# A change to a kernel

A Trainium2 kernel in Tile. Each change is traced through the code before it is run; then its result is given, and at the end why.

## The inputs

From the reference program:

~~~python
D_MODEL = 1024
BATCH = 1
SEQ = 512
DEPTH = 1
D_MIX = 2 * D_MODEL
D_POOL = D_MIX // 2
D_MLSTM = D_MIX - D_POOL
POOL_WINDOWS = (2, 4, 8, 16)
N_POOL_GROUPS = len(POOL_WINDOWS)
POOL_GROUP_DIM = D_POOL // N_POOL_GROUPS
N_HEADS = 4
HEAD_DIM = D_MLSTM // N_HEADS
QKV_BLOCK = 4
N_QKV_BLOCKS = D_MLSTM // QKV_BLOCK
CONV_WIDTH = 5
CHUNK = 128
N_DIRS = 2
EPS = 1e-6
NEG_INF = -1e30
DEPTH_2 = 2
N_MIXERS = 2
HEAD_DIM_2 = 64
ROPE_THETA = 10000.0
NORM_EPS = 1e-6
NSA_HEADS = 16
NSA_KV_HEADS = 4
CMP_LEN = 32
CMP_STRIDE = 16
CMP_HIDDEN = 256
SLC_LEN = 64
SLC_TOPK = 16
WIN_LEN = 512
FORCE_BONUS = 1e4
SLC_Q_CHUNK = 16
NSA_IN_DIM = NSA_HEADS * HEAD_DIM_2 + 6 * NSA_KV_HEADS * HEAD_DIM_2 + 3 * NSA_HEADS
SWA_HEADS = 16
SWA_KV_HEADS = 2
SWA_WINDOW = 128
SWA_IN_DIM = SWA_HEADS * HEAD_DIM_2 + 2 * SWA_KV_HEADS * HEAD_DIM_2
Q_BLOCK = 128
D_FF = 2816
CONV_WIDTH_2 = 3
N_A = (DEPTH_2 + 1) // 2
N_B = DEPTH_2 // 2
_drawn_inputs = setup_inputs
def setup_inputs(seed=0):
    out = dict(first_inputs(seed))
    for name, value in second_inputs(seed + 1).items():
        if name != "x":
            out[name + "_2"] = value
    return out
def setup_inputs(seed=0):
    import zlib
    import numpy as np
    out = dict(_drawn_inputs(seed))
    spreads = {}
    factors = {'conv_b': 3.187,
     'nsa_cmp_pe_2': 6.799,
     'nsa_gate_b_2': 3.787,
     'swa_b_qkv_2': 2.982,
     'swa_sinks_2': 59.28,
     'swa_b_o_2': 23.921,
     'ffn_conv_b_2': 3.977,
     'norm_mix_2': 6.056,
     'norm_ffn_2': 2.712,
     'norm_final_2': 7.768}
    for name, (base, spread) in spreads.items():
        noise = np.random.default_rng([zlib.crc32(name.encode()), seed]).standard_normal(out[name].shape)
        drawn = base * np.exp(spread * noise) if base else spread * noise
        out[name] = __import__('jax').numpy.asarray(drawn.astype(out[name].dtype))
    for name, factor in factors.items():
        out[name] = (out[name] * factor).astype(out[name].dtype)
    return out
~~~

## The kernel

This version passes the check below. Parts that the changes do not touch are left out, as marked.

~~~python
from contextlib import ExitStack
import numpy as np
import concourse.bacc as bacc
import concourse.bass as bass
import concourse.tile as tile
from concourse import mybir
from concourse.bass_utils import run_bass_kernel_spmd
from concourse.masks import make_identity
F32 = mybir.dt.float32
F32R = mybir.dt.float32r
BF16 = mybir.dt.bfloat16
I32 = mybir.dt.int32
AF = mybir.ActivationFunctionType
OP = mybir.AluOpType
AX = mybir.AxisListType.X
PSUM = bass.MemoryType.PSUM
D = 1024
T = 512
NT = 4
KC = 8
DFF = 2816
NF = DFF // 128
SEGS = ((0, 8), (8, 8), (16, 6))
EPS = 1e-6
NEG = -1e30
POOL_WINDOWS = (2, 4, 8, 16)
PADS = {"l0a": 8, "nsa": 16, "swa": 0, "ffn0": 16, "ffn1": 0}
class Model:
    def __init__(self, ctx, tc, a, out):
# ... lines 30 to 34 left out
        con = self.con = ctx.enter_context(tc.tile_pool(name="con", bufs=1))
        self.per = ctx.enter_context(tc.tile_pool(name="per", bufs=1))
        self.wp = ctx.enter_context(tc.tile_pool(name="wp", bufs=1))
        self.ps = ctx.enter_context(tc.tile_pool(name="ps", bufs=1, space=PSUM))
        self.H = self.per.tile([128, KC, T], F32, name="H")
        self.first_loads()
        self.ident = con.tile([128, 128], F32, name="ident")
        make_identity(nc, self.ident)
        self.identb = con.tile([128, 128], BF16, name="identb")
        make_identity(nc, self.identb)
        self.perm = con.tile([128, 128], F32, name="perm")
        for b in range(4):
            nc.gpsimd.tensor_copy(self.perm[:, 32 * b:32 * b + 32], self.ident[:, 32 * (b ^ 1):32 * (b ^ 1) + 32])
        self.ones = con.tile([128, 1], F32, name="ones")
        nc.gpsimd.memset(self.ones, 1.0)
    def first_loads(self):
        nc, a = self.nc, self.a
        vec = self.con.tile([128, a["vecs"].shape[1]], F32, name="vec")
        warm = self.con.tile([128, 1], F32, name="warm")
# ... lines 54 to 57 left out
        r = self.wp.tile([128, 1024], F32, name=self.n("wr"), tag="wr", bufs=3)
        h = self.wp.tile([128, 1024], F32R, name=self.n("wh"), tag="wh", bufs=3)
        l = self.wp.tile([128, 1024], F32R, name=self.n("wl"), tag="wl", bufs=3)
# ... lines 61 to 68 left out
    def place(self, pool, name):
        if PADS[name]:
            pool.tile([128, PADS[name]], F32, name="pad" + name)
    def v(self, name, i=0, n=1):
        o = self.voff[name][0] + i
        return self.vec[:, o:o + n]
    def n(self, s):
        self.uid += 1
        return f"{s}{self.uid}"
    def psum(self, tag, bufs, shape=(128, 512)):
        return self.ps.tile(list(shape), F32, name=self.n(tag), tag=tag, bufs=bufs)
    def mm_ps(self, shape=(128, 512)):
        return self.psum("mm", 2, shape)
    def tp_ps(self, shape=(128, 512)):
        return self.psum("tp", 2, shape)
    def s_ps(self, shape=(128, 512)):
        return self.psum("S", 3, shape)
    def o_ps(self, shape=(128, 512)):
        return self.psum("po", 1, shape)
    def wide_ps(self, shape=(128, 512)):
        self.rot_ps = (self.rot_ps + 1) % 6
        return (self.mm_ps, self.s_ps, self.s_ps, self.mm_ps, self.s_ps, self.o_ps)[self.rot_ps](shape)
    def raw(self, dram, i, cols=1024):
        r = self.wp.tile([128, 1024], F32, name=self.n("wr"), tag="wr", bufs=3)
        self.nc.sync.dma_start(r[:, :cols], dram[i])
        return r
    def unit(self, dram, i, cols=1024):
        nc = self.nc
        r = self.raw(dram, i, cols)
        h = self.wp.tile([128, 1024], F32R, name=self.n("wh"), tag="wh", bufs=3)
        l = self.wp.tile([128, 1024], F32R, name=self.n("wl"), tag="wl", bufs=3)
        nc.scalar.copy(h[:, :cols], r[:, :cols])
        (nc.gpsimd if self.wpool else nc.vector).tensor_tensor(l[:, :cols], r[:, :cols], h[:, :cols], op=OP.subtract)
        return h, l
    def mm3(self, ps, wh, wl, xh, xl, first, last):
        mm = self.nc.tensor.matmul
        mm(ps, wh, xh, start=first, stop=False)
        mm(ps, wh, xl, start=False, stop=False)
        mm(ps, wl, xh, start=False, stop=last)
    def linear(self, dram, i, xh, xl, nk=KC, m=128, wide=False, pre=None, n=T):
        wh, wl = pre or self.unit(dram, i, nk * m)
        ps = self.wide_ps() if wide else self.mm_ps()
        for k in range(nk):
            c = slice(k * m, (k + 1) * m)
            self.mm3(ps[:m, :n], wh[:, c], wl[:, c], xh[k], xl[k], k == 0, k == nk - 1)
        return ps
    def split(self, src, pool, tag, bufs, shape=(128, 512), scale=None):
        nc = self.nc
        h = pool.tile(list(shape), F32R, name=self.n(tag + "h"), tag=tag + "h", bufs=bufs)
        l = pool.tile(list(shape), F32R, name=self.n(tag + "l"), tag=tag + "l", bufs=bufs)
        self.split_into(h, l, src, scale)
        return h, l
    def split_into(self, h, l, src, scale=None):
        nc = self.nc
        if scale is None:
            nc.scalar.copy(h, src)
            nc.vector.tensor_tensor(l, src, h, op=OP.subtract)
        else:
            nc.scalar.activation(h, src, AF.Copy, scale=scale)
            nc.vector.scalar_tensor_tensor(l, src, scale, h, op0=OP.mult, op1=OP.subtract)
    def newton(self, var, n):
        nc, V = self.nc, self.nc.vector
        t = lambda s, d=F32: self.con.tile([128, n], d, name=self.n(s), tag=s, bufs=2)
        yi, y, hv, q = t("nwi", I32), t("nwy"), t("nwh"), t("nwq")
        V.tensor_single_scalar(yi, var.bitcast(I32), 1, op=OP.logical_shift_right)
        V.tensor_scalar(y.bitcast(I32), yi, -1, 0x5F3759DF, op0=OP.mult, op1=OP.add)
        V.tensor_scalar(hv, var, -0.5, None, op0=OP.mult)
        for it in range(3):
            V.tensor_tensor(q, y, y, op=OP.mult)
            V.tensor_tensor(q, q, hv, op=OP.mult)
            V.scalar_tensor_tensor(y, q, 1.5, y, op0=OP.add, op1=OP.mult)
        return y
    def newton_col(self, var):
        V = self.nc.vector
        t = lambda s, d=F32: self.con.tile([128, 1], d, name=self.n(s), tag="c" + s, bufs=2)
        yi, y, hv, q = t("nwi", I32), t("nwy"), t("nwh"), t("nwq")
        V.tensor_single_scalar(yi, var.bitcast(I32), 1, op=OP.logical_shift_right)
        V.tensor_scalar(y.bitcast(I32), yi, -1, 0x5F3759DF, op0=OP.mult, op1=OP.add)
        V.tensor_scalar(hv, var, -0.5, None, op0=OP.mult)
        for it in range(3):
            V.scalar_tensor_tensor(q, y, hv, y, op0=OP.mult, op1=OP.mult)
            V.scalar_tensor_tensor(y, q, 1.5, y, op0=OP.add, op1=OP.mult)
        return y
    def colsum(self, acc):
        ps = self.tp_ps([128, NT])
        for j in range(NT):
            self.nc.tensor.matmul(ps[:, j:j + 1], acc[:, j * 128:(j + 1) * 128], self.ones,
                                  start=True, stop=True)
        return ps
    def bcast(self, col, out):
        ps = self.tp_ps()
        for j in range(NT):
            self.nc.tensor.matmul(ps[:, j * 128:(j + 1) * 128],
                                  col[:, j:j + 1].to_broadcast([128, 128]), self.ident,
                                  start=True, stop=True)
        self.nc.scalar.copy(out, ps)
    def rstd(self, acc):
        ps = self.colsum(acc)
        var = self.con.tile([128, NT], F32, name=self.n("var"), tag="var", bufs=2)
        self.nc.vector.tensor_scalar(var, ps, 1.0 / D, EPS, op0=OP.mult, op1=OP.add)
        return self.newton(var, NT)
    def xin(self, k, gain):
        nc = self.nc
        h = self.per.tile([128, T], F32R, name=self.n("xh"), tag="xh", bufs=KC)
        l = self.per.tile([128, T], F32R, name=self.n("xl"), tag="xl", bufs=KC)
        self.split_into(h, l, self.H[:, k, :], gain)
        return h, l
    def accsq(self, k, acc, scale=None, late=2):
        nc = self.nc
        dst = self.per.tile([128, T], F32, name=self.n("sq"), tag="sq", bufs=5)
        acc = dst if k == 0 else acc
        if scale is None:
            nc.scalar.activation(dst, self.H[:, k, :], AF.Square)
        else:
            nc.scalar.activation(dst, self.H[:, k, :], AF.Square, scale=scale)
        if k:
            e = nc.vector if k >= KC - late else nc.gpsimd
            e.tensor_tensor(acc, acc, dst, op=OP.add)
        return acc
    def norm_x(self, gname):
        xs = [self.xin(k, self.v(gname, k)) for k in range(KC)]
        return [x[0] for x in xs], [x[1] for x in xs]
    def norm_y(self, late=2):
        acc = None
        for k in range(KC):
            acc = self.accsq(k, acc, late=late)
        return self.rstd(acc)
    def norm_first(self, lin, norm_y, n=3):
        pre = [lin(0)]
        y = norm_y()
        pre += [lin(i) for i in range(1, n)]
        return pre, y
    def norm_row(self, y):
        rb = self.per.tile([128, T], F32, name=self.n("rb"), tag="rb", bufs=1)
        self.bcast(y, rb)
        return rb
    def first_block(self):
        tc, nc, a = self.tc, self.nc, self.a
        V, G, S, PE = nc.vector, nc.gpsimd, nc.scalar, nc.tensor
        with ExitStack() as ctx:
            lp = ctx.enter_context(tc.tile_pool(name="l0", bufs=1))
            mxp = lp.tile([128, KC, T + 4], F32, name="mxp")
            cc = lp.tile([128, KC, T], F32, name="cc")
# ... lines 212 to 214 left out
            gp_ = l0g.enter_context(tc.tile_pool(name="l0g", bufs=1))
# ... lines 216 to 220 left out
            weff = gp_.tile([128, 16, 100], F32, name="weff")
            G.memset(weff, 0.0)
            for m in range(KC):
                ps = pre[m] if m < 2 else self.linear(a["w_in"], m, xh, xl, wide=True)
                V.tensor_tensor(mxp[:, m, 2:T + 2], ps, rb, op=OP.mult)
                acc = gp_.tile([128, T], F32, name=self.n("cv"), tag="cv", bufs=2)
# ... lines 227 to 241 left out
            with tc.tile_pool(name="l0a", bufs=1) as pp:
                self.pool_mixer(pp, xh, xl, rb)
            with tc.tile_pool(name="l0b", bufs=1) as hp:
                self.mlstm(hp, mxp, cc, xh, xl, rb)
    def fold_gates(self, gp_, weff):
        nc, a = self.nc, self.a
        V = nc.vector
        wg = gp_.tile([128, 24, 4, 16], F32, name="wg")
        co = gp_.tile([128, 24, 4], F32, name="co")
# ... lines 251 to 260 left out
    def gates(self, lp, pp, gps):
        nc = self.nc
        V, G, S, PE = nc.vector, nc.gpsimd, nc.scalar, nc.tensor
        t = lambda s, p=pp: p.tile([36, T], F32, name=s)
# ... lines 265 to 268 left out
        S.activation(ex, ex, AF.Exp, scale=-1.0)
        S.activation(ex, ex, AF.Ln, bias=1.0)
        V.scalar_tensor_tensor(lf, lf, 0.0, ex, op0=OP.min, op1=OP.subtract)
# ... lines 272 to 275 left out
        V.tensor_tensor_scan(B[fw], one(fw), lf[fw], 0.0, op0=OP.mult, op1=OP.add)
        V.tensor_tensor_scan(B[bw, ::-1], one(bw), lf[bw, ::-1], 0.0, op0=OP.mult, op1=OP.add)
        V.tensor_tensor(g, g, B, op=OP.subtract)
        V.tensor_tensor_scan(M[fw], g[fw], g[fw], 0.0, op0=OP.max, op1=OP.max)
        V.tensor_tensor_scan(M[bw, ::-1], g[bw, ::-1], g[bw, ::-1], 0.0, op0=OP.max, op1=OP.max)
        V.tensor_tensor(B, B, M, op=OP.add)
        nmh = lp.tile([36, T], F32R, name="nmh")
        nml = lp.tile([36, T], F32R, name="nml")
        S.activation(nmh, M, AF.Copy, scale=-1.0)
        V.scalar_tensor_tensor(nml, M, -1.0, nmh, op0=OP.mult, op1=OP.subtract)
        identr = lp.tile([36, 36], F32R, name="identr")
# ... lines 287 to 289 left out
    def gate_cols(self):
        V, S, PE = self.nc.vector, self.nc.scalar, self.nc.tensor
# ... lines 292 to 297 left out
        gcol = lp.tile([128, NT, 36], F32, name="gcol")
        ecol = lp.tile([128, NT, 36], F32, name="ecol")
# ... lines 300 to 302 left out
    def pool_mixer(self, pp, xh, xl, rb):
        nc, a = self.nc, self.a
        V, G, S, PE = nc.vector, nc.gpsimd, nc.scalar, nc.tensor
        W = T + 16
        self.place(pp, "l0a")
        pinv = pp.tile([128, 4, 16], F32, name="pinv")
# ... lines 309 to 312 left out
        def mix(g, pw, ph, pl, zs):
            for i in range(2):
                ps = self.mm_ps()
                for k in range(2):
                    c = slice((g % 2) * 512 + i * 256 + k * 128, (g % 2) * 512 + i * 256 + k * 128 + 128)
                    self.mm3(ps, pw[0][:, c], pw[1][:, c], ph[k], pl[k], k == 0, k == 1)
                z = zs[i]
                V.scalar_tensor_tensor(z, ps, self.v("pool_scale", 2 * g + i), z, op0=OP.mult, op1=OP.mult)
                h, l = self.split(z, pp, "yp", KC)
                yh.append(h)
                yl.append(l)
        for g, w in enumerate(POOL_WINDOWS):
# ... lines 325 to 327 left out
            for i in range(2):
                ps = self.linear(a["w_in"], 8 + 4 * g + i, xh, xl, wide=True)
                up = pp.tile([128, W], F32, name=self.n("up"), tag="up", bufs=2)
# ... lines 331 to 334 left out
                for st in range(g + 1):
                    n = pp.tile([128, W], F32, name=self.n("sw"), tag="sw", bufs=3)
# ... lines 337 to 356 left out
            for i in range(2):
                ps = self.linear(a["w_in"], 8 + 4 * g + 2 + i, xh, xl, wide=True)
                z = pp.tile([128, T], F32, name=self.n("pz"), tag="pz", bufs=3)
# ... lines 360 to 367 left out
    def mlstm(self, hp, mxp, cc, xh, xl, rb):
        nc, a = self.nc, self.a
        V, G, S, PE = nc.vector, nc.gpsimd, nc.scalar, nc.tensor
        gcol, ecol, nmh, nml, identr = self.gate_tiles
        ST = {}
        def qk(hd):
# ... lines 374 to 391 left out
            vh = hp.tile([128, NT, 258], F32R, name=self.n("vh"), tag="vh", bufs=2)
            vl = hp.tile([128, NT, 258], F32R, name=self.n("vl"), tag="vl", bufs=2)
# ... lines 394 to 404 left out
            mb = hp.tile([128, 2, T], F32, name=self.n("mb"), tag="mb", bufs=1)
# ... lines 406 to 413 left out
        def scores(hd):
            qh, ql, kh, kl, vh, vl, mb = ST[hd]
            P = {}
            for i in range(NT):
# ... lines 418 to 421 left out
                for d in range(2):
                    t0, t1 = (128 * i, T) if d == 0 else (0, 128 * (i + 1))
                    w = t1 - t0
                    e = hp.tile([128, T], F32, name=self.n("e"), tag="e", bufs=4)
# ... lines 426 to 432 left out
                    ph = hp.tile([128, w], F32R, name=self.n("ph"), tag=f"ph{d}{i}", bufs=1)
                    pl = hp.tile([128, w], F32R, name=self.n("pl"), tag=f"pl{d}{i}", bufs=1)
# ... lines 435 to 437 left out
        def values(hd, P):
            qh, ql, kh, kl, vh, vl, mb = ST[hd]
            mv = hp.tile([128, NT, 2], F32, name=self.n("mv"), tag="mv", bufs=2)
            hs = hp.tile([128, NT, 256], F32, name=self.n("hs"), tag="hs", bufs=1)
            for j in range(NT):
                num = []
                rd = hp.tile([128, 2], F32, name=self.n("rd"), tag="rd", bufs=2)
# ... lines 445 to 459 left out
                st = hp.tile([128, 6], F32, name=self.n("st"), tag="st", bufs=2)
# ... lines 461 to 463 left out
        def tail(hd, hs, mv):
            var = hp.tile([128, NT], F32, name=self.n("lv"), tag="lv", bufs=2)
# ... lines 466 to 477 left out
        def mz(m):
            ps = self.linear(a["w_in"], 24 + m, xh, xl)
            V.tensor_tensor(mxp[:, m, 2:T + 2], ps, rb, op=OP.mult)
        def silu(ms):
            for m in ms:
                z = mxp[:, m, 2:T + 2]
                self.tc.keep_in_program_order(S.activation(z, z, AF.Silu))
        qk(0)
        for hd in range(4):
            P = scores(hd)
# ... lines 488 to 503 left out
        for m in range(KC):
            ps = self.linear(a["w_out"], 8 + m, yh, yl, wide=True)
            V.tensor_tensor(self.H[:, m, :], ps, self.H[:, m, :], op=OP.add)
    def mm3h(self, ps, lh, ll, rh, rl, first, last):
        mm = self.nc.tensor.matmul
        mm(ps, lh, rh, start=first, stop=False)
        mm(ps, lh, rl, start=False, stop=False)
        mm(ps, ll, rh, start=False, stop=last)
    def mid_norm_x(self):
        V = self.nc.vector
        gg = self.con.tile([128, KC], F32, name="gg")
        V.tensor_tensor(gg, self.v("norm_out_g", 0, KC), self.v("norm_mix0", 0, KC), op=OP.mult)
        xh, xl = [], []
        for k in range(KC):
            h, l = self.xin(k, gg[:, k:k + 1])
            xh.append(h)
            xl.append(l)
        return xh, xl
    def mid_norm_y(self):
        V = self.nc.vector
# ... lines 524 to 528 left out
        ps = self.colsum(a2)
        v2 = self.con.tile([128, NT], F32, name="v2")
        V.tensor_tensor(v2, y1, y1, op=OP.mult)
        V.tensor_tensor(v2, v2, ps, op=OP.mult)
        V.tensor_scalar(v2, v2, 1.0 / D, EPS, op0=OP.mult, op1=OP.add)
        y2 = self.newton(v2, NT)
        V.tensor_tensor(y2, y2, y1, op=OP.mult)
        return y2, y1
    def rot_half(self, pool, src):
        r = self.per.tile([128, T], F32, name=self.n("rot"), tag="sq", bufs=5)
        for b in range(4):
            self.nc.sync.dma_start(r[32 * b:32 * b + 32], src[32 * (b ^ 1):32 * (b ^ 1) + 32])
        return r
    def rope(self, pool, ps, cs, out, bias=None):
        V, G, S = self.nc.vector, self.nc.gpsimd, self.nc.scalar
        x = self.per.tile([128, T], F32, name=self.n("sq"), tag="sq", bufs=5)
        if bias is None:
            S.copy(x, ps)
        else:
            S.activation(x, ps, AF.Identity, bias=bias)
            ps = x
        r = self.rot_half(pool, x)
        G.tensor_tensor(r, r, cs[1], op=OP.mult)
        V.tensor_tensor(out, ps, cs[0], op=OP.mult)
        V.tensor_tensor(out, out, r, op=OP.add)
    def rope_pe(self, x, cs, out):
        V = self.nc.vector
        ps = self.tp_ps()
        self.nc.tensor.matmul(ps, self.perm, x, start=True, stop=True)
        V.tensor_tensor(out, x, cs[0], op=OP.mult)
        r = self.per.tile([128, T], F32, name=self.n("rot"), tag="sq", bufs=5)
        V.tensor_tensor(r, ps, cs[1], op=OP.mult)
        V.tensor_tensor(out, out, r, op=OP.add)
    def dup_k(self, kh, kl, kf, gp):
        V, S = self.nc.vector, self.nc.scalar
        s = slice(64 * gp, 64 * gp + 64)
        o = slice(64 - 64 * gp, 128 - 64 * gp)
        S.activation(kh[s], kf[s], AF.Copy, scale=0.125)
        V.scalar_tensor_tensor(kl[s], kf[s], 0.125, kh[s], op0=OP.mult, op1=OP.subtract)
        S.copy(kh[o], kh[s])
        S.copy(kl[o], kl[s])
    def stack_q(self, pool, qf, par, bufs):
        V, S = self.nc.vector, self.nc.scalar
        qs = pool.tile([128, T], F32R, name=self.n("qs"), tag="qs", bufs=bufs)
        s = slice(64 * par, 64 * par + 64)
        o = slice(64 - 64 * par, 128 - 64 * par)
        S.copy(qs[s], qf[s])
        V.tensor_tensor(qs[o], qf[s], qs[s], op=OP.subtract)
        return qs
    def stack_pair(self, pool, qf, bufs, lbufs):
        nc = self.nc
        a, b = [pool.tile([128, T], F32R, name=self.n("qs"), tag="qs", bufs=bufs) for _ in range(2)]
        lo = pool.tile([128, T], F32R, name=self.n("ql"), tag="ql", bufs=lbufs)
        self.split_into(a, lo, qf)
        for o, i in ((b[64:128], a[64:128]), (b[0:64], lo[64:128]), (a[64:128], lo[0:64])):
            nc.sync.dma_start(o.bitcast(F32), i.bitcast(F32))
        return [a, b]
    def v_nat(self, pool, vT, tag, bufs):
        nc = self.nc
        ps = self.tp_ps([128, NT, 2, 64])
        for j in range(NT):
            nc.tensor.transpose(ps[:, j], vT[:, j * 128:(j + 1) * 128], self.ident)
        v = pool.tile([128, NT, 2, 128], F32R, name=self.n(tag), tag=tag, bufs=bufs)
        self.split_into(v[:, :, :, 0:64], v[:, :, :, 64:128], ps)
        return v
    def attn_consts(self, pool):
        nc = self.nc
        G = nc.gpsimd
        self.caus = pool.tile([128, 128], BF16, name="caus")
        G.memset(self.caus, 0.0)
        G.affine_select(self.caus, self.caus, pattern=[[-1, 128]], base=0, channel_multiplier=1,
                        compare_op=OP.is_ge, fill=NEG)
    def pt_bank(self, pool, srcs):
        ps = self.tp_ps([128, 2, 2, 128])
        for x in range(2):
            for h in range(2):
                self.nc.tensor.transpose(ps[:, x, h, :], srcs[x][h], self.ident)
        return self.split(ps, pool, "pt", 3, shape=(128, 2, 2, 128))
    def pv(self, o, v, ph, pl, first, last):
        self.nc.tensor.matmul(o, v, ph, start=first, stop=False)
        self.nc.tensor.matmul(o, v, pl, start=False, stop=last)
    def o_evac(self, pool, po, oh, ol, jp, cp=None):
        nc = self.nc
        V, S = nc.vector, nc.scalar
        c = slice(256 * jp, 256 * jp + 256)
        t = pool.tile([128, 2, 128], F32, name=self.n("ot"), tag="ot", bufs=2)
# ... lines 615 to 623 left out
    def nsa(self):
        tc, nc, a = self.tc, self.nc, self.a
        V, G, S, PE = nc.vector, nc.gpsimd, nc.scalar, nc.tensor
        with tc.tile_pool(name="nsa", bufs=1) as ap:
            self.place(ap, "nsa")
            self.attn_consts(ap)
            cos = ap.tile([128, T], F32, name="cos")
            sin = ap.tile([128, T], F32, name="sin")
            bd = ap.tile([128, 4, 64], F32, name="bd")
            vbd = ap.tile([64, 4, 128], F32, name="vbd")
            gn = ap.tile([128, NT, 48], F32, name="gn")
            cmb = ap.tile([128, NT, 32], F32, name="cmb")
            rm = ap.tile([128, NT, 2], F32, name="rm")
            G.memset(bd, 0.0)
            G.memset(vbd, 0.0)
            G.memset(cmb, 0.0)
            G.affine_select(cmb, cmb, pattern=[[128, NT], [-16, 32]], base=-31, channel_multiplier=1,
                            compare_op=OP.is_ge, fill=NEG)
            G.memset(rm, 1.0)
            G.affine_select(rm, rm, pattern=[[128, NT], [0, 2]], base=-31, channel_multiplier=1,
                            compare_op=OP.is_ge, fill=0.0)
            nc.scalar.dma_start(cos, a["rope"][0])
            nc.scalar.dma_start(sin, a["rope"][1])
            xh, xl = self.mid_norm_x()
            X = {}
            pre, (y2, y1) = self.norm_first(lambda i: self.linear(a["nsa_w"], i, xh, xl, wide=True),
                                            self.mid_norm_y)
            rb = self.norm_row(y2)
            for t in (cos, sin):
                V.tensor_tensor(t, t, rb, op=OP.mult)
            cs = (cos, sin)
            pe = ap.tile([128, 2, 32], F32, name="pe")
            nc.scalar.dma_start(pe, a["cmp_pe"])
            w2 = ap.tile([128, 2, 2, 128], F32, name="w2", tag="pth", bufs=3)
            nc.scalar.dma_start(w2, a["cmp_w2"])
            K, VV, Q, O = {}, {}, {}, {}
            def kproj(hf, wide=False):
                for b in range(2):
                    ps = self.linear(a["nsa_w"], 4 + 8 * hf + b, xh, xl, wide=wide)
                    kf = ap.tile([128, T], F32, name=self.n("kf"), tag="kf", bufs=2)
                    self.rope(ap, ps, cs, kf)
                    for gp in range(2):
                        if b == 0:
                            K[2 * hf + gp] = [ap.tile([128, 2, T], F32R, name=self.n("kd"), tag=x, bufs=2)
                                              for x in ("kdh", "kdl")]
                        kh, kl = K[2 * hf + gp]
                        self.dup_k(kh[:, b], kl[:, b], kf, gp)
            def vproj(hf, wide=False):
                for b in range(2):
                    ps = self.linear(a["nsa_w"], 6 + 8 * hf + b, xh, xl, wide=wide)
                    vT = ap.tile([128, T], F32, name=self.n("vT"), tag="kf", bufs=2)
                    V.tensor_tensor(vT, ps, rb, op=OP.mult)
                    VV[b, hf] = self.v_nat(ap, vT, f"vn{b}", 1)
            def qproj(p, wide=False):
                g = p // 2
                ps = self.linear(a["nsa_w"], 8 + 8 * (p // 4) + p % 4, xh, xl, wide=wide)
                qf = ap.tile([128, T], F32, name=self.n("qf"), tag="kf", bufs=2)
                self.rope(ap, ps, cs, qf)
                q = [self.stack_q(ap, qf, par, 6) for par in range(2)]
                Q[p] = [q, qf]
            def cprobs(p):
                Q[p][1] = self.cmp_probs(ap, p, Q[p][1], bd, gn, cmb, rm)
            def cvals(p):
                Q[p][1] = self.cmp_vals(ap, p, Q[p][1], vbd)
            def att(fill):
                steps = [(p, j) for p in range(8) for j in range(NT)]
                P = {}
                soft = lambda p, j: self.nsa_soft(ap, p, j, Q[p][0], K[p // 2], gn)
                for f in fill.get(-1, ()):
                    f()
                P[0] = soft(0, 0)
                for n, (p, j) in enumerate(steps):
# ... lines 696 to 699 left out
                    if j == 0:
                        if p < 5:
                            oh = ap.tile([128, T], F32R, name=self.n("oh"), tag="oh", bufs=5)
                            ol = ap.tile([128, T], F32R, name=self.n("ol"), tag="ol", bufs=5)
                        else:
                            oh = self.per.tile([128, T], F32R, name=self.n("oh"), tag="xh", bufs=KC)
                            ol = self.per.tile([128, T], F32R, name=self.n("ol"), tag="xl", bufs=KC)
                        O[p] = (oh, ol)
                    if j % 2 == 0:
                        po = self.o_ps([128, 2, 2, 128])
                    self.nsa_vals(ap, p, j, P.pop(n), VV, po)
                    if j % 2 == 1:
                        self.o_evac(ap, po, oh, ol, j // 2, Q[p][1])
            def wo(hf, ms, wide=False):
                oh, ol = zip(*[O[4 * hf + i] for i in range(4)])
                for m in ms:
                    ps = self.linear_half(a["nsa_wo"], hf, m, oh, ol, wide)
                    V.tensor_tensor(self.H[:, m, :], ps, self.H[:, m, :], op=OP.add)
            def cproj(kv):
                blk = [ap.tile([128, 8, 124], F32, name=self.n("blk"), tag="p", bufs=4) for _ in range(2)]
                for m in range(2):
                    i = 2 * kv + m
                    ps = pre[i] if i < 3 else self.linear(a["nsa_w"], i, xh, xl, wide=True)
                    f = ap.tile([128, T], F32, name=self.n("cf"), tag="kf", bufs=2)
                    if kv == 0:
                        self.rope(ap, ps, cs, f)
                    else:
                        V.tensor_tensor(f, ps, rb, op=OP.mult)
                    self.cmp_blocks(blk, f, m, pe[:, kv])
                return blk
            def gate_proj():
                ps = self.linear(a["nsa_g"], 0, xh, xl, m=48, wide=True)
                gt = ap.tile([48, T], F32, name="gt", tag="kf", bufs=2)
                V.tensor_tensor(gt, ps[:48], rb[:48], op=OP.mult)
                V.tensor_scalar(gt, gt, self.v("nsa_gate_b")[:48], None, op0=OP.add)
                gp = self.tp_ps([128, NT, 48])
                for j in range(NT):
                    PE.transpose(gp[:, j, :], gt[:, j * 128:(j + 1) * 128], self.ident[:48, :48])
                S.activation(gn, gp, AF.Exp, scale=-1.0)
                V.tensor_scalar(gn, gn, 1.0, None, op0=OP.add)
                V.reciprocal(gn, gn)
            def settle():
                r1 = ap.tile([128, T], F32, name="r1", tag="kf", bufs=2)
                self.bcast(y1, r1)
                for k in range(KC):
                    V.scalar_tensor_tensor(self.H[:, k, :], self.H[:, k, :], self.v("norm_out_g", k), r1,
                                           op0=OP.mult, op1=OP.mult)
            bk = cproj(0)
            bv = cproj(1)
            kproj(0, True)
            self.compress(ap, 0, bk, w2, bd, vbd)
            self.compress(ap, 1, bv, w2, bd, vbd)
            settle()
            gate_proj()
# ... lines 754 to 758 left out
            L = lambda f, *x: (lambda: f(*x))
            fill = {}
            add = lambda p, j, f, *x: fill.setdefault(4 * p + j, []).append(L(f, *x))
            add(0, 1, cprobs, 1)
            add(0, 2, qproj, 2)
# ... lines 764 to 770 left out
            add(3, 0, kproj, 1)
# ... lines 772 to 788 left out
            wo(1, range(8), True)
    def linear_half(self, dram, hf, m, xh, xl, wide=False):
        if m % 2 == 0:
            self.wo = self.unit(dram, 4 * hf + m // 2)
        ps = self.wide_ps() if wide else self.mm_ps()
        for k in range(4):
            c = slice((m % 2) * 512 + k * 128, (m % 2) * 512 + k * 128 + 128)
            self.mm3(ps, self.wo[0][:, c], self.wo[1][:, c], xh[k], xl[k], k == 0, k == 3)
        return ps
    def cmp_probs(self, ap, p, qf, bd, gn, cmb, rm):
        nc = self.nc
        V, G, S, PE = nc.vector, nc.gpsimd, nc.scalar, nc.tensor
        g = p // 2
        sh = [128, NT, 2, 32]
        pc = ap.tile(sh, F32, name=self.n("pc"), tag="pc", bufs=2)
        cs = self.tp_ps(sh)
# ... lines 805 to 807 left out
        mx = ap.tile([128, NT, 2], F32, name=self.n("cmx"), tag="cmx", bufs=2)
        V.tensor_reduce(mx, pc, axis=AX, op=OP.max)
        G.tensor_tensor(pc, pc, mx[:, :, :, None].to_broadcast(sh), op=OP.subtract)
        S.activation(pc, pc, AF.Exp)
        V.tensor_reduce(mx, pc, axis=AX, op=OP.add)
# ... lines 813 to 815 left out
        V.tensor_tensor(mx, mx, rm, op=OP.mult)
        G.tensor_tensor(pc, pc, mx[:, :, :, None].to_broadcast(sh), op=OP.mult)
        return pc
    def cmp_vals(self, ap, p, pc, vbd):
        nc = self.nc
        S, PE = nc.scalar, nc.tensor
# ... lines 822 to 825 left out
        pct = self.per.tile([64, T], F32, name=self.n("pct"), tag="sq", bufs=5)
# ... lines 827 to 829 left out
        cpt = ap.tile([128, T], F32, name=self.n("cpt"), tag="cpt", bufs=2)
        S.copy(cpt, cp)
        return cpt
    def nsa_soft(self, ap, p, j, q, kv, gn):
        nc = self.nc
        V, G, S, PE = nc.vector, nc.gpsimd, nc.scalar, nc.tensor
# ... lines 836 to 838 left out
        nm = ap.tile([128, 2, 2, 2], F32, name=self.n("nm"), tag="nm", bufs=3)
        P = []
        for h in range(2):
            qj = q[h][:, j * 128:(j + 1) * 128]
            t2 = ap.tile([128, 2, T if j > 1 else 256], F32, name=self.n("p"), tag="p" if j > 1 else "p0", bufs=4)
# ... lines 844 to 877 left out
    def nsa_vals(self, ap, p, j, P, VV, po):
        g, hf = p // 2, p // 4
        blocks = [(b, i) for i in range(j + 1) for b in range(2)]
        for x in range(0, len(blocks), 2):
            two = blocks[x:x + 2]
            ph, pl = self.pt_bank(ap, [[P[2 * h + b][:, i * 128:(i + 1) * 128] for h in range(2)]
                                       for b, i in two])
            for y, (b, i) in enumerate(two):
                self.pv(po[:, j % 2], VV[b, hf][:, i, g % 2, :], ph[:, y], pl[:, y],
                        x + y == 0, x + y == len(blocks) - 1)
    def cmp_blocks(self, blk, f, m, pe):
        nc = self.nc
        for gp in range(2):
            g = 2 * m + gp
            s = slice(64 * gp, 64 * gp + 64)
            fv = f[s].rearrange("p (c l) -> p l c", l=16)
            for lp in range(2):
                for hi in range(2):
                    e = nc.gpsimd if lp and hi else nc.vector
                    o = blk[hi][64 * lp:64 * lp + 64, :, g * 31:(g + 1) * 31]
                    pb = pe[s, 16 * hi + lp:16 * hi + 16:2]
                    e.tensor_tensor(o, fv[:, lp::2, hi:31 + hi], pb[:, :, None].to_broadcast([64, 8, 31]),
                                    op=OP.add)
    def compress(self, pool, kv, blk, w2, bd, vbd):
        nc, a = self.nc, self.a
        V, S, PE = nc.vector, nc.scalar, nc.tensor
        hps = [self.wide_ps([128, 124]) for _ in range(2)]
        for q in range(4):
            w = self.raw(a["cmp_w1"], 4 * kv + q)
            for jj in range(4):
                j = 4 * q + jj
                for m in range(2):
                    PE.matmul(hps[m], w[:, jj * 256 + m * 128:jj * 256 + m * 128 + 128], blk[j // 8][:, j % 8, :],
                              start=(j == 0), stop=(j == 15))
        x = pool.tile([128, 2, 124], F32, name=self.n("gx"), tag="pc", bufs=2)
        t = pool.tile([128, 2, 124], F32, name=self.n("gt_"), tag="pc", bufs=2)
        for m in range(2):
            S.copy(x[:, m], hps[m])
        V.tensor_tensor(t, x, x, op=OP.mult)
        V.tensor_scalar(t, t, 0.044715, 1.0, op0=OP.mult, op1=OP.add)
        V.tensor_tensor(t, t, x, op=OP.mult)
        S.activation(t, t, AF.Tanh, scale=0.7978845608028654)
        V.scalar_tensor_tensor(x, t, 1.0, x, op0=OP.add, op1=OP.mult)
        V.tensor_scalar(x, x, 0.5, None, op0=OP.mult)
        if kv == 0:
            ps = self.tp_ps([128, 4, 31])
            for m in range(2):
                PE.matmul(ps, w2[:, 0, m, :], x[:, m, :], start=(m == 0), stop=(m == 1))
            V.tensor_scalar(bd[0:64, :, 0:31], ps[0:64], 0.125, None, op0=OP.mult)
            V.tensor_scalar(bd[64:128, :, 32:63], ps[64:128], 0.125, None, op0=OP.mult)
        else:
            ps = self.tp_ps([31, 4, 64])
            for g in range(4):
                for m in range(2):
                    PE.matmul(ps[:, g, :], x[:, m, g * 31:(g + 1) * 31], w2[:, 1, m, 0:64],
                              start=(m == 0), stop=(m == 1))
            for h in range(2):
                V.tensor_copy(vbd[32 * h:32 * h + 31, :, h * 64:h * 64 + 64], ps)
    def swa_tables(self):
        tc, nc, a = self.tc, self.nc, self.a
        V, G = nc.vector, nc.gpsimd
        self.swa_ctx = ExitStack()
        ap = self.swa_early = self.swa_ctx.enter_context(tc.tile_pool(name="swae", bufs=1))
        prev = ap.tile([128, 128], BF16, name="prev")
# ... lines 942 to 945 left out
        cos = ap.tile([128, T], F32, name="cos")
        sin = ap.tile([128, T], F32, name="sin")
        nc.scalar.dma_start(cos, a["rope"][0])
        nc.scalar.dma_start(sin, a["rope"][1])
        sk = ap.tile([128, 32], F32, name="sk")
# ... lines 951 to 953 left out
    def swa(self):
        tc, nc, a = self.tc, self.nc, self.a
        V, G, S, PE = nc.vector, nc.gpsimd, nc.scalar, nc.tensor
        ep = self.swa_early
        prev, cos, sin, sk = self.swa_tabs
        with tc.tile_pool(name="swa", bufs=1) as ap:
# ... lines 960 to 964 left out
            Q, O = {}, {}
            def proj(i, wide=False):
                ps = pre[i] if i < 3 else self.linear(a["swa_w"], i, xh, xl, wide=wide)
                t = ep.tile([128, T], F32, name=self.n("pj"), tag="pj", bufs=2)
                V.tensor_tensor(t, ps, rb, op=OP.mult)
                return t
            def qproj(p, wide=False):
                t = proj(2 + p, wide)
                qf = ap.tile([128, T], F32, name=self.n("qf"), tag="qf", bufs=2)
                if p == 0:
                    S.activation(t, t, AF.Identity, bias=self.v("swa_b", p))
                    self.rope_pe(t, cs, qf)
                else:
                    self.rope(ep, t, cs, qf, bias=self.v("swa_b", p))
                if p:
                    Q[p] = self.stack_pair(ap, qf, 8, 2)
                else:
                    Q[p] = [self.stack_q(ap, qf, par, 8) for par in range(2)]
            def soft(p, j):
# ... lines 984 to 997 left out
                nm = ap.tile([128, 2, 2], F32, name=self.n("nm"), tag="nm", bufs=4)
                V.tensor_reduce(nm[:, 0], sp[:, :, :w], axis=AX, op=OP.max, negate=True)
                t = ap.tile([128, 2, 256], F32, name=self.n("p"), tag="p", bufs=6)
# ... lines 1001 to 1008 left out
            def vals(p, j, t, po):
# ... lines 1010 to 1015 left out
                th = ap.tile([128, 2, 2, 128], F32R, name=self.n("pth"), tag="pth", bufs=3)
                tl = ap.tile([128, 2, 2, 128], F32R, name=self.n("ptl"), tag="ptl", bufs=3)
# ... lines 1018 to 1022 left out
            def att(fill, ahead):
                steps = [(p, j) for p in range(8) for j in range(NT)]
                P = [soft(*x) for x in steps[:ahead]]
                for n, (p, j) in enumerate(steps):
# ... lines 1027 to 1030 left out
                    if j == 0:
                        if p < 5:
                            oh = ap.tile([128, T], F32R, name=self.n("oh"), tag="oh", bufs=5)
                            ol = ap.tile([128, T], F32R, name=self.n("ol"), tag="ol", bufs=5)
                        else:
                            oh = self.per.tile([128, T], F32R, name=self.n("oh"), tag="xh", bufs=KC)
                            ol = self.per.tile([128, T], F32R, name=self.n("ol"), tag="xl", bufs=KC)
# ... lines 1038 to 1043 left out
            def wo(g, ms, wide=False):
                oh, ol = zip(*[O[4 * g + i] for i in range(4)])
                for m in ms:
                    ps = self.linear_half(a["swa_wo"], g, m, oh, ol, wide)
                    if g == 0:
                        V.scalar_tensor_tensor(self.H[:, m, :], ps, self.v("swa_b_o", m), self.H[:, m, :],
                                               op0=OP.add, op1=OP.add)
                    else:
                        V.tensor_tensor(self.H[:, m, :], ps, self.H[:, m, :], op=OP.add)
            t = proj(0, True)
            kf = ep.tile([128, T], F32, name="kf")
            S.activation(t, t, AF.Identity, bias=self.v("swa_b", 8))
            self.rope_pe(t, cs, kf)
            K = [[ep.tile([128, T], F32R, name=self.n("kd"), tag=x + str(gp)) for x in ("kdh", "kdl")]
# ... lines 1058 to 1062 left out
            VV = self.v_nat(ep, t, "vn", 1)
            VZ = ap.tile([128, NT, 2, 128], F32R, name="vz")
# ... lines 1065 to 1069 left out
            L = lambda f, *x: (lambda: f(*x))
# ... lines 1071 to 1084 left out
    def ffn(self, l):
        tc, nc, a = self.tc, self.nc, self.a
        V, G, S, PE = nc.vector, nc.gpsimd, nc.scalar, nc.tensor
        if l:
            self.fin = self.ctx.enter_context(tc.tile_pool(name="fin", bufs=1))
            self.nf = self.fin.tile([128, D], F32, name="nf")
            nc.scalar.dma_start(self.nf, bass.AP(tensor=a["norm_final"].tensor, offset=a["norm_final"].offset,
                                                 ap=[[0, 128], [1, D]]))
        with tc.tile_pool(name=f"ffn{l}", bufs=1) as fp:
# ... lines 1094 to 1099 left out
            def up(seg):
                f0, nf = SEGS[seg]
                gh, gl = [], []
                for f in range(f0, f0 + nf):
                    ps = gu(2 * f)
                    t = fp.tile([128, T + 2], F32, name=self.n("fa"), tag="fa", bufs=2)
                    G.memset(t[:, 0:2], 0.0)
                    V.tensor_tensor(t[:, 2:T + 2], ps, rb, op=OP.mult)
                    c = fp.tile([128, T], F32, name=self.n("fc"), tag="fc", bufs=3)
# ... lines 1109 to 1119 left out
            def down(seg, g, more=None, ws=None):
                f0, nf = SEGS[seg]
                for m in range(KC):
                    if more and 1 <= m < 7:
                        ws.append(next(more))
                    ps = self.linear(a[f"ffn_d{l}{seg}"], m, g[0], g[1], nk=nf, wide=True)
                    V.tensor_tensor(self.H[:, m, :], ps, self.H[:, m, :], op=OP.add)
            def last_weights():
                for f in range(SEGS[2][1]):
                    r = self.raw(a["ffn_dn"], f)
                    if f < 4:
                        w = [[self.per.tile([128, T], F32R, name=self.n("lw"), tag=t, bufs=KC) for _ in range(2)]
                             for t in ("xh", "xl")]
                    else:
                        w = [[self.fin.tile([128, T], F32R, name=self.n("lw")) for _ in range(2)] for _ in range(2)]
                    for c in range(2):
                        self.split_into(w[0][c], w[1][c], r[:, 512 * c:512 * c + 512])
                    yield w
            def down_last(g, ws):
# ... lines 1139 to 1141 left out
                for j in range(NT):
                    tc_ = slice(128 * j, 128 * j + 128)
                    ss = fin.tile([128, 4], F32, name=self.n("ss"), tag="ss", bufs=2)
                    o = fin.tile([128, D], F32, name=self.n("fo"), tag="fo", bufs=2)
                    for hf in range(2):
# ... lines 1147 to 1157 left out
                        sq = fin.tile([128, T], F32, name=self.n("fs"), tag="fs", bufs=2)
# ... lines 1159 to 1177 left out
VECS = [("norm_in_g", 8), ("conv_w", 40), ("conv_b", 8), ("skip_w", 8), ("mh_norm_w", 8), ("pool_scale", 8),
# ... lines 1179 to 1181 left out
VOFF = {}
# ... lines 1183 to 1186 left out
def _build(tc, a, out):
    with ExitStack() as ctx:
        m = Model(ctx, tc, a, out)
        stages = [m.first_block, m.nsa, lambda: (m.swa_tables(), m.ffn(0)), m.swa, lambda: m.ffn(1)]
        for s in stages:
            s()
def _cols(x):
    x = np.asarray(x).reshape(-1, 128)
    return np.ascontiguousarray(x.T)
def _tiles(w, m=128):
    k, n = w.shape
    return np.ascontiguousarray(
        w.reshape(k // 128, 128, n // m, m).transpose(2, 1, 0, 3).reshape(n // m, 128, (k // 128) * m))
def _halves(w):
    x = w.reshape(2, 4, 128, 4, 2, 128).transpose(0, 3, 2, 4, 1, 5)
    return np.ascontiguousarray(x.reshape(8, 128, 1024))
def _blockdiag(w):
    out = np.zeros((128, 8, 128), w.dtype)
    b = w.reshape(8, 32, 4, 4)
    for n in range(32):
        out[4 * n:4 * n + 4, :, 4 * n:4 * n + 4] = b[:, n].transpose(1, 0, 2)
    return out.reshape(128, 1024)
def layout(i):
    i = {k: np.asarray(x) for k, x in i.items()}
    A = {}
# ... lines 1212 to 1222 left out
    bd = np.stack([_blockdiag(x) for x in (hd[0].transpose(0, 2, 1), hd[1].transpose(0, 2, 1), hd[2])]).reshape(3, 128, 4, 256)
# ... lines 1224 to 1246 left out
    for hf in range(2):
        parts += [t[hf:hf + 1] for t in tk[2:]] + [tq[4 * hf:4 * hf + 4]]
    A["nsa_w"] = np.concatenate(parts)
    A["nsa_g"] = _tiles(np.ascontiguousarray(wn[:, 2560:2608]), 48)
# ... lines 1251 to 1260 left out
    w2 = i["nsa_cmp_w2_2"][0].reshape(2, 2, 128, 64).transpose(2, 0, 1, 3)
# ... lines 1262 to 1283 left out
    src = {"norm_in_g": i["norm_in_g"][0], "conv_w": i["conv_w"][0], "conv_b": i["conv_b"][0],
           "skip_w": i["skip_w"][0], "mh_norm_w": i["mh_norm_w"][0], "pool_scale": i["pool_scale"][0],
           "norm_out_g": i["norm_out_g"], "norm_mix0": i["norm_mix_2"][0], "norm_mix1": i["norm_mix_2"][1],
           "norm_ffn0": i["norm_ffn_2"][0], "norm_ffn1": i["norm_ffn_2"][1],
           "swa_b": i["swa_b_qkv_2"][0], "swa_b_o": i["swa_b_o_2"][0],
           "ffn_cw0": i["ffn_conv_w_2"][0], "ffn_cw1": i["ffn_conv_w_2"][1],
# ... lines 1290 to 1293 left out
def _body(tc, *aps, names):
    _build(tc, dict(zip(names, aps[:-1])), aps[-1])
def kernel(**inputs):
    A = layout(inputs)
    names = list(A)
    nc = bacc.Bacc("TRN2", target_bir_lowering=False, num_devices=1, dynamic_dma_scratch_size=4096)
    aps = [nc.dram_tensor(n, A[n].shape, mybir.dt.from_np(A[n].dtype), kind="ExternalInput").ap() for n in names]
    out = nc.dram_tensor("out", (T, D), F32, kind="ExternalOutput").ap()
    with tile.TileContext(nc) as tc:
        _body(tc, *aps, out, names=names)
    if not nc.is_finalized():
        nc.finalize()
    r = run_bass_kernel_spmd(nc, [A], core_ids=[0])
    return np.ascontiguousarray(r.results[0]["out"])[None]
~~~

## The check

Each version is built for the chip and then run in the instruction-level simulator with its race detector on. The run must end, and the outputs must be finite and agree with the reference within bounds. A version can fail by a data race, a semaphore race, a deadlock, NaN or inf, wrong values, a read of memory that it has not written, or a refusal by the build. The simulator fills memory that was never written with NaN and refuses most reads of bytes that still belong to an earlier tile. Tile gives a tile its slot at its first write; tiles of one tag take their slots in the order in which the code first writes them, while other ready work may be reordered; a deadlock over slots is found when the kernel is built.

## Change 1, to the kernel above

~~~diff
--- before.py
+++ after.py
@@ -534,12 +534,12 @@
         y2 = self.newton(v2, NT)
         V.tensor_tensor(y2, y2, y1, op=OP.mult)
         return y2, y1
-    def rot_half(self, pool, src):
+    def rot_half(self, pool, src, e=None):
         r = self.per.tile([128, T], F32, name=self.n("rot"), tag="sq", bufs=5)
         for b in range(4):
-            self.nc.sync.dma_start(r[32 * b:32 * b + 32], src[32 * (b ^ 1):32 * (b ^ 1) + 32])
+            (e or self.nc.sync).dma_start(r[32 * b:32 * b + 32], src[32 * (b ^ 1):32 * (b ^ 1) + 32])
         return r
-    def rope(self, pool, ps, cs, out, bias=None):
+    def rope(self, pool, ps, cs, out, bias=None, e=None):
         V, G, S = self.nc.vector, self.nc.gpsimd, self.nc.scalar
         x = self.per.tile([128, T], F32, name=self.n("sq"), tag="sq", bufs=5)
         if bias is None:
@@ -547,7 +547,7 @@
         else:
             S.activation(x, ps, AF.Identity, bias=bias)
             ps = x
-        r = self.rot_half(pool, x)
+        r = self.rot_half(pool, x, e)
         G.tensor_tensor(r, r, cs[1], op=OP.mult)
         V.tensor_tensor(out, ps, cs[0], op=OP.mult)
         V.tensor_tensor(out, out, r, op=OP.add)
@@ -657,11 +657,16 @@
             w2 = ap.tile([128, 2, 2, 128], F32, name="w2", tag="pth", bufs=3)
             nc.scalar.dma_start(w2, a["cmp_w2"])
             K, VV, Q, O = {}, {}, {}, {}
-            def kproj(hf, wide=False):
+            def kproj(hf, wide=False, e=None):
+                kfs = []
                 for b in range(2):
                     ps = self.linear(a["nsa_w"], 4 + 8 * hf + b, xh, xl, wide=wide)
                     kf = ap.tile([128, T], F32, name=self.n("kf"), tag="kf", bufs=2)
-                    self.rope(ap, ps, cs, kf)
+                    self.rope(ap, ps, cs, kf, e=e)
+                    kfs.append(kf)
+                return kfs
+            def kdup(hf, kfs):
+                for b, kf in enumerate(kfs):
                     for gp in range(2):
                         if b == 0:
                             K[2 * hf + gp] = [ap.tile([128, 2, T], F32R, name=self.n("kd"), tag=x, bufs=2)
@@ -722,13 +727,21 @@
                     ps = pre[i] if i < 3 else self.linear(a["nsa_w"], i, xh, xl, wide=True)
                     f = ap.tile([128, T], F32, name=self.n("cf"), tag="kf", bufs=2)
                     if kv == 0:
-                        self.rope(ap, ps, cs, f)
+                        self.rope(ap, ps, cs, f, e=nc.scalar)
                     else:
                         V.tensor_tensor(f, ps, rb, op=OP.mult)
                     self.cmp_blocks(blk, f, m, pe[:, kv])
                 return blk
-            def gate_proj():
-                ps = self.linear(a["nsa_g"], 0, xh, xl, m=48, wide=True)
+            def cmp_load(i):
+                if i < 5:
+                    w = [ap.tile([128, T], F32R, name=self.n("cw"), tag=t, bufs=5).bitcast(F32) for t in ("oh", "ol")]
+                    for c in range(2):
+                        nc.sync.dma_start(w[c], a["cmp_w1"][i, :, 512 * c:512 * c + 512])
+                else:
+                    t = self.raw(a["cmp_w1"], i)
+                    w = [t[:, 512 * c:512 * c + 512] for c in range(2)]
+                return w
+            def gate_proj(ps):
                 gt = ap.tile([48, T], F32, name="gt", tag="kf", bufs=2)
                 V.tensor_tensor(gt, ps[:48], rb[:48], op=OP.mult)
                 V.tensor_scalar(gt, gt, self.v("nsa_gate_b")[:48], None, op0=OP.add)
@@ -746,11 +759,16 @@
                                            op0=OP.mult, op1=OP.mult)
             bk = cproj(0)
             bv = cproj(1)
-            kproj(0, True)
-            self.compress(ap, 0, bk, w2, bd, vbd)
-            self.compress(ap, 1, bv, w2, bd, vbd)
+            cw = [cmp_load(i) for i in range(8)]
+            kfs = kproj(0, True, nc.scalar)
+            hk = self.compress_first(0, bk, cw)
+            self.compress(ap, 0, hk, w2, bd, vbd)
+            kdup(0, kfs)
+            hv = self.compress_first(1, bv, cw)
+            gps = self.linear(a["nsa_g"], 0, xh, xl, m=48, wide=True)
+            self.compress(ap, 1, hv, w2, bd, vbd)
             settle()
-            gate_proj()
+            gate_proj(gps)
             vproj(0, True)
             qproj(0, True)
             cprobs(0)
@@ -768,7 +786,7 @@
             add(2, 1, cvals, 2)
             add(2, 1, cprobs, 3)
             add(2, 3, cvals, 3)
-            add(3, 0, kproj, 1)
+            add(3, 0, lambda: kdup(1, kproj(1)))
             add(3, 1, cprobs, 4)
             add(3, 3, qproj, 5)
             add(3, 3, cvals, 4)
@@ -898,17 +916,20 @@
                     pb = pe[s, 16 * hi + lp:16 * hi + 16:2]
                     e.tensor_tensor(o, fv[:, lp::2, hi:31 + hi], pb[:, :, None].to_broadcast([64, 8, 31]),
                                     op=OP.add)
-    def compress(self, pool, kv, blk, w2, bd, vbd):
-        nc, a = self.nc, self.a
-        V, S, PE = nc.vector, nc.scalar, nc.tensor
+    def compress_first(self, kv, blk, cw):
         hps = [self.wide_ps([128, 124]) for _ in range(2)]
         for q in range(4):
-            w = self.raw(a["cmp_w1"], 4 * kv + q)
+            w = cw[4 * kv + q]
             for jj in range(4):
                 j = 4 * q + jj
                 for m in range(2):
-                    PE.matmul(hps[m], w[:, jj * 256 + m * 128:jj * 256 + m * 128 + 128], blk[j // 8][:, j % 8, :],
-                              start=(j == 0), stop=(j == 15))
+                    c = (jj % 2) * 256 + m * 128
+                    self.nc.tensor.matmul(hps[m], w[jj // 2][:, c:c + 128], blk[j // 8][:, j % 8, :],
+                                          start=(j == 0), stop=(j == 15))
+        return hps
+    def compress(self, pool, kv, hps, w2, bd, vbd):
+        nc, a = self.nc, self.a
+        V, S, PE = nc.vector, nc.scalar, nc.tensor
         x = pool.tile([128, 2, 124], F32, name=self.n("gx"), tag="pc", bufs=2)
         t = pool.tile([128, 2, 124], F32, name=self.n("gt_"), tag="pc", bufs=2)
         for m in range(2):
~~~

### Trace

1. The hunks in order.
- `rot_half`/`rope` gain `e`: the queue that issues the four swap DMAs into the "sq" tile `r`.
- `kproj` now returns `kfs` (two "kf" tiles, bufs=2); the `dup_k` calls into "kdh"/"kdl" move to a new `kdup`.
- `cproj` with kv == 0 issues the swap DMAs from `nc.scalar`.
- New `cmp_load(i)`: i < 5 loads two [128,512] halves into tags "oh" and "ol" (bufs=5) through a F32 bitcast of an F32R tile; i = 5, 6, 7 go through `self.raw`, tag "wr", bufs=3.
- `gate_proj` takes its PSUM tile as an argument.
- Main sequence: all eight `cmp_load` calls, `kproj(0)`, `compress_first(0)`, `compress(0)`, `kdup(0)`, `compress_first(1)`, gate linear, `compress(1)`, `settle`, `gate_proj`.
- The fill entry at (3, 0) becomes `kdup(1, kproj(1))`.
- `compress` is split; `compress_first` holds the 32 matmuls into two `wide_ps` tiles and indexes `w[jj // 2][:, c:c + 128]`.

2. Indices in `compress_first`. The old column was `jj * 256 + m * 128` in a 1024-wide row. The new one is half `jj // 2`, column `(jj % 2) * 256 + m * 128`.
- jj=0, m=0: half 0, col 0, absolute 0.
- jj=1, m=1: half 0, col 384; old 384.
- jj=2, m=0: half 1, col 0, absolute 512; old 512.
- jj=3, m=1: half 1, col 384, absolute 896; old 896.
`cw[4 * kv + q]` matches the old `self.raw(a["cmp_w1"], 4 * kv + q)`. The arithmetic agrees.

3. The new DMAs. The Trainium skill, "DMA: Bandwidth & Descriptors", states that a float32r destination always counts as a cast and that casts are GpSimd only. The destination `w[c]` is `.bitcast(F32)` and the source is F32, so the sync DMA is a plain copy. The swap DMAs on `nc.scalar` are F32 to F32, 32 partitions each, SBUF to SBUF; the same page lists ACT as a hardware DGE issuer for plain copies. Each follows `S.copy(x, ps)` on the scalar queue and reads `x`; Tile tracks that read after write. The matmul operands stay F32 on both sides (`w` view and `blk`). The Trainium skill does not say whether a F32 view of a tile declared F32R is accepted as a matmul operand.

4. Tags "oh" and "ol". `cmp_load(0..4)` takes five tiles of each, which is all of bufs=5. The shape [128, T] equals the attention tiles, so the pool does not grow. The readers are `compress_first(0)` for cw[0..3] and `compress_first(1)` for cw[4]. The next writers are the `oh`/`ol` tiles in `att`, later in the code than both. Both halves are fully written before being read. No cycle arises from these tags alone.

5. Tag "wr", bufs=3. The question: do the early loads leave a slot for the weight loads that follow? Code order of first writes after `cproj(1)`:
- W1: `self.raw(a["cmp_w1"], 5)`, read in `compress_first(1)` as `cw[4 * 1 + 1]`.
- W2: `self.raw(a["cmp_w1"], 6)`, read as `cw[6]`.
- W3: `self.raw(a["cmp_w1"], 7)`, read as `cw[7]`.
- W4: `self.unit(a["nsa_w"], 4)` in `kproj(0)`, b=0: `r = self.raw(dram, i, cols)`.
- W5: `self.unit(a["nsa_w"], 5)`, b=1.
- W6: the `nsa_g` unit.
W1 to W3 fill the three slots. Tiles of one tag are first written in code order, so W4 cannot go before W3. W4 needs W1 released, and W1 is released after the q=1 matmuls of `compress_first(1)`. W5 needs W2, released after q=2. So `kproj(0)` can only run if `compress_first(1)` runs ahead of it, against code order. Other ready work may be reordered, so this depends on whether `compress_first(1)` needs anything behind `kproj(0)`.

6. PSUM tags. `wide_ps` advances `rot_ps` and picks from (mm, S, S, mm, S, po), with bufs 2, 3 and 1. Six consecutive wide tiles follow:
- A1, A2: `kproj(0, True)` b=0, b=1.
- A3, A4: `hps` of `compress_first(0)`.
- A5, A6: `hps` of `compress_first(1)`.
`compress(0)` uses `tp_ps` only and `kdup` uses no PSUM, so nothing else advances the rotation between them. The start value of `rot_ps` depends on left-out lines, so all six starts are run:
- start 0: mm, S, S, mm, S, po. A5 is S, as is A2.
- start 1: S, S, mm, S, po, mm. A6 is mm after A3 (mm); A5 is po.
- start 2: S, mm, S, po, mm, S. A5 shares mm with A2, A6 shares S with A1.
- start 3: mm, S, po, mm, S, S. A5 and A6 share S with A2.
- start 4: S, po, mm, S, S, mm. A5 shares S with A1.
- start 5: po, mm, S, S, mm, S. A5 shares mm with A2.

7. Five starts. With start 2 or 4, a tile of `compress_first(1)` is first written after A1; A1's matmuls read `wh`/`wl` made from W4; W4 needs W1's slot; W1 is released by matmuls into `hps[0]` and `hps[1]` both (`for m in range(2)`). The cycle is closed. With start 0, 3 or 5, A5 follows A2; A2 needs W5; W5 follows W4 in tag order and needs a slot from W1..W3, each read by matmuls into A5. Closed as well.

8. Start 1. A5 (po) and A6 (mm) share no tag with A1, A2 (S, S). A6 is first written after A3 (mm). A3's first matmul, j=0, m=0, reads `cw[0]` and `bk`, both ready without `kproj`. A4 is S and must follow A1 and A2. A6 needs only A3's first write and a second mm slot. If the scheduler pulled single matmuls into A3, then the whole of `compress_first(1)`, ahead of `kproj`, the slots would free. From the printed lines: `mid_norm`'s `pre` takes three wide tiles and `cproj(1)` one more, but the earlier count in `first_block`, `pool_mixer` and `__init__` is left out, so the start cannot be formed. One start of six escapes, and only through deep reordering.

9. Tag "kf", bufs=2. `kfs` holds both slots until `kdup(0)`. The next writers, `r1` in `settle` and `gt`, come after `kdup(0, kfs)` in the code. At fill (3, 0) `kdup(1, kproj(1))` reads both tiles at once. In `kdup`, `K[...]` is created at b == 0 for gp 0, 1, two tiles per tag with bufs=2. The count fits.

10. `gps` lifetime. It is the seventh wide tile, held across `compress(1)` and `settle`, which use only `tp_ps`. `gate_proj(gps)` reads `ps[:48]`, written by `linear(..., m=48)`. It repeats A1's tag; A1 is released by `rope`. This adds no further cycle.

11. Weighing. Indices, dtypes and the "oh", "ol", "kf" counts hold. The three raw tiles W1..W3 occupy every "wr" slot while `kproj(0)` needs two more before their readers, and in five of six rotation starts PSUM tag order ties those readers behind `kproj`. That cycle should be found at build time as a deadlock over slots. A refusal of the bitcast matmul operand is a lesser possibility; a pass needs start 1 with reordering. The forecast is a deadlock.

Verdict before the run: it deadlocks (chance of passing: 10 in 100).

### Result

The version deadlocked.

~~~text
DeadlockException: Deadlock detected!
Tile wr715_3732 (needed by I-3733, InstDMACopy from kernel.py::93) is waiting for a slot of tag 'wr' of pool 'wp' (bufs=3); all of that tag's slots are held by wr712_3726, wr713_3728, wr714_3730.
If the tiles on a line above must be live at the same time, raise bufs= for their tag or give some of them another tag.
  line 1323, in kernel: with tile.TileContext(nc) as tc:
~~~

## Trying a fix

Step 5 found the fault, and step 7 its likely closure through PSUM. `wr712_3726`, `wr713_3728` and `wr714_3730` are W1 to W3; `wr715_3732`, refused at I-3733 with bufs=3, is W4. A repair must issue W1 to W3 after the weights of `kproj(0)`.

~~~diff
--- before.py
+++ after.py
@@ -760,6 +760,7 @@
             bk = cproj(0)
             bv = cproj(1)
-            cw = [cmp_load(i) for i in range(8)]
+            cw = [cmp_load(i) for i in range(5)]
             kfs = kproj(0, True, nc.scalar)
+            cw += [cmp_load(i) for i in range(5, 8)]
             hk = self.compress_first(0, bk, cw)
             self.compress(ap, 0, hk, w2, bd, vbd)
~~~

The two `kproj(0)` units now precede the three raw tiles in tag "wr", and their slots return once split. The `nsa_g` unit follows and waits only for `compress_first(1)`, which needs nothing behind it. No tile is added. Remaining risks are faults that the build had not reached: the F32 view of the "oh" and "ol" tiles in a matmul, or the two "kf" tiles held at (3, 0) beside a query tile. A pass is likely. Chance of passing: 85 in 100.

The patched version passed the check.

The run confirms the cause and its cure in the check; the patched version was not run on a chip. The patch cures the fault and keeps the split, giving up only the issue of three raw loads ahead of `kproj(0)`'s weights. "A repair must issue W1 to W3 after the weights of `kproj(0)`" is too strong: by the code, a fourth "wr" slot, if space allows, another tag, or moving W3 alone behind those weights would also break the cycle; no run tested any of these.

## Why change 1 failed

The rule comes from the code and the message: three long-lived tiles fill three slots, and a fourth is needed before their release. The message does not name the edge that holds `compress_first(1)` behind `kproj`; PSUM tag order in `wide_ps` is one route. Before the change, each `cmp_w1` unit was loaded inside `compress`, right before its matmuls, so no other "wr" tile came between a load and its readers.

On a chip. The build stops while the instructions are being ordered, so no program exists and nothing reaches a chip.

The trace in hindsight. Step 5 decided it. One sentence of step 5 is false: W5 does not need W2 released, since it may take any free slot of the tag, and W4's slot is free again once the copy and the subtraction in `unit` have read it. The conclusion stands, because W5 follows W4 and W4 itself finds no slot. Step 8 rested on the left-out start of `rot_ps`; the result shows that no escape by reordering occurred, without naming the start. The doubt in step 3 about the F32 view of an F32R tile as a matmul operand is settled for the build and the simulator, since the patched version keeps it and passes. The patched version also keeps the "oh", "ol" and "kf" counts of steps 4 and 9.

To carry over. When loads are hoisted into a shared pool tag, list every other tile of that tag first written between the hoisted loads and their last reader; if a reader of a hoisted load must wait for one of them, through data or through tag order, the hoisted tiles still held plus those of the others that are live at the same time must fit in `bufs`. In the patched version there is none, so three held tiles fit in three slots.
